# A change to a kernel

A Trainium2 kernel in raw Bass. Each change is traced through the code before it is run; then its result is given, and at the end why.

## The inputs

From the reference program:

~~~python
D_MODEL = 1024
BATCH = 1
SEQ = 512
DEPTH = 2
CHUNK = 64
Q_BLOCK = 128
EPS = 1e-6
SSD_HEAD_DIM = 64
SSD_WIDTH = D_MODEL // 2
SSD_HEADS = SSD_WIDTH // SSD_HEAD_DIM
SSD_GROUPS = 2
SSD_STATE = 64
CONV_WIDTH = 4
XBC_WIDTH = SSD_WIDTH + 2 * SSD_GROUPS * SSD_STATE
POOL_WINDOWS = (2, 4, 8, 16)
POOL_GROUPS = len(POOL_WINDOWS)
POOL_WIDTH = D_MODEL // 4
POOL_GROUP_DIM = POOL_WIDTH // POOL_GROUPS
SB_HEAD_DIM = 64
SB_WIDTH = D_MODEL // 4
SB_HEADS = SB_WIDTH // SB_HEAD_DIM
MIX_WIDTH = SSD_WIDTH + POOL_WIDTH + SB_WIDTH
IN_WIDTH = SSD_WIDTH + XBC_WIDTH + SSD_HEADS + POOL_WIDTH + 3 * SB_WIDTH
PEER_HEADS = 8
PEER_TOPK = 16
N_KEYS = 128
N_EXPERTS = N_KEYS * N_KEYS
PEER_QDIM = 256
PEER_HALF = PEER_QDIM // 2
PEER_BLOCK = 128
kernel_name = "hybrid_ssd_pool_stickbreak_peer"
_drawn_inputs = setup_inputs
def setup_inputs(seed: int = 0):
    key = jax.random.key(seed)
    ks = jax.random.split(key, 22)
    L, D = DEPTH, D_MODEL
    f32 = jnp.float32
    nrm = jax.random.normal
    dt0 = jnp.exp(jax.random.uniform(ks[9], (L, SSD_HEADS), f32,
                                     float(np.log(1e-3)), float(np.log(1e-1))))
    return {
        'x': nrm(ks[0], (BATCH, SEQ, D), f32),
        'c': nrm(ks[1], (BATCH, D), f32),
        'ada_w': nrm(ks[2], (L, D, 6 * D), f32) * (0.5 * D ** -0.5),
        'ada_b': nrm(ks[3], (L, 6 * D), f32) * 0.01,
        'mix_norm_g': 1.0 + 0.05 * nrm(ks[4], (L, D), f32),
        'ffn_norm_g': 1.0 + 0.05 * nrm(ks[5], (L, D), f32),
        'w_in': nrm(ks[6], (L, D, IN_WIDTH), f32) * D ** -0.5,
        'conv_w': nrm(ks[7], (L, CONV_WIDTH, XBC_WIDTH), f32) * CONV_WIDTH ** -0.5,
        'conv_b': nrm(ks[8], (L, XBC_WIDTH), f32) * 0.01,
        'dt_bias': dt0 + jnp.log(-jnp.expm1(-dt0)),
        'a_log': jnp.log(jax.random.uniform(ks[10], (L, SSD_HEADS), f32, 1.0, 16.0)),
        'd_skip': 1.0 + 0.05 * nrm(ks[11], (L, SSD_HEADS), f32),
        'ssd_norm_g': 1.0 + 0.05 * nrm(ks[12], (L, SSD_WIDTH), f32),
        'pool_w': nrm(ks[13], (L, POOL_GROUPS, POOL_GROUP_DIM, POOL_GROUP_DIM), f32) * POOL_GROUP_DIM ** -0.5,
        'pool_scale': 1.0 + 0.1 * nrm(ks[14], (L, POOL_WIDTH), f32),
        'w_out': nrm(ks[15], (L, MIX_WIDTH, D), f32) * MIX_WIDTH ** -0.5,
        'peer_wq': nrm(ks[16], (L, D, PEER_HEADS * PEER_QDIM), f32) * D ** -0.5,
        'peer_keys': nrm(ks[17], (L, PEER_HEADS, 2, N_KEYS, PEER_HALF), f32) * PEER_HALF ** -0.5,
        'peer_u': nrm(ks[18], (L, N_EXPERTS, D), f32) * D ** -0.5,
        'peer_v': nrm(ks[19], (L, N_EXPERTS, D), f32),
        'final_norm_g': 1.0 + 0.05 * nrm(ks[20], (D,), f32),
    }
def setup_inputs(seed=0):
    import zlib
    import numpy as np
    out = dict(_drawn_inputs(seed))
    spreads = {}
    factors = {'conv_b': 3.489}
    for name, (base, spread) in spreads.items():
        noise = np.random.default_rng([zlib.crc32(name.encode()), seed]).standard_normal(out[name].shape)
        drawn = base * np.exp(spread * noise) if base else spread * noise
        out[name] = jnp.asarray(drawn.astype(out[name].dtype))
    for name, factor in factors.items():
        out[name] = (out[name] * factor).astype(out[name].dtype)
    return out
~~~

## The kernel

This version passes the check below. Parts that the changes do not touch are left out, as marked.

~~~python
from contextlib import ExitStack
import concourse.bass as bass
from concourse import mybir
F32 = mybir.dt.float32
F32R = mybir.dt.float32r
U32 = mybir.dt.uint32
ALU = mybir.AluOpType
ACT = mybir.ActivationFunctionType
AX = mybir.AxisListType
P = 128
LAYERS = 2
D = 1024
KT = D // P
T = 512
NT = T // P
EPS = 1e-6
HEADS = 8
HD = 64
# ... lines 19 to 21 left out
N_IN = 18
# ... lines 23 to 27 left out
OUT0 = N_IN
WQ0 = OUT0 + N_OUT
# ... lines 30 to 33 left out
assert EV0 % 2 == 0 and U0 % 2 == 0 and WQ0 % 2 == 0 and OUT0 % 2 == 0
PAD = 16
PJW = PAD + T
ADA_SETS = 3
ADA_COLS = 2 * D
ADA_GROUPS = ADA_COLS // T
# ... lines 40 to 51 left out
TD = T - TG
# ... lines 53 to 79 left out
def stores_of(n):
    return [(c, part) for c in range(GSTORED) for part in range(STORES)
            if (c + 1) * CHUNK_QUADS - 1 in quads_of(n - part)]
# ... lines 83 to 119 left out
    def __init__(self, eng, sem, settled=None):
        self.eng, self.sem, self.settled, self.n = eng, sem, settled, 0
# ... lines 122 to 131 left out
def build(nc, xT, cT, final_g, adaw, wst, params, keysT, u_0, u_1, v_0, v_1, g_dram, a_dram, outT):
    u_rows, v_rows = (u_0, u_1), (v_0, v_1)
    ctx = ExitStack()
    with ctx:
        def sb(name, shape, dt=F32, where=ctx):
            return where.enter_context(nc.sbuf_tensor(name, shape, dt))
        def sem(name):
# ... lines 139 to 145 stand in the diff
        inv_count = sb("inv_count", [P, 2, PAD])
        htok2 = sb("htok2", [P, D])
        slot_of = sb("slot_of", [P, PH])
        token_of = sb("token_of", [P, EXTRA])
        x = sb("x", [P, KT, T])
# ... lines 151 to 156 left out
        over_h = ExitStack()
        vacc = sb("vacc", [P, D], where=over_h)
        vacc2 = sb("vacc2", [P, D], where=over_h)
        over_h.close()
        hH = sb("hH", [P, KT, T], F32R)
        hL = sb("hL", [P, KT, T], F32R)
# ... lines 163 to 170 left out
        def ada_place(n):
# ... lines 172 to 182 left out
            if n % 2 == 0:
                return nrm[:, :, :].rearrange("p a t -> p (a t)")
# ... lines 185 to 190 left out
        pools = ExitStack()
# ... lines 192 to 194 left out
        pools.close()
        mixer = ExitStack()
        pj = sb("pj", [P, N_IN, PJW], where=mixer)
        h32 = sb("h32", [P, KT, T], where=mixer)
        nrm = sb("nrm", [P, 4, T], where=mixer)
        start = ExitStack()
        first_ada = sb("first_ada", [P, 3, ADA_COLS], where=start)
        start.close()
        W4 = [T - P * i for i in range(NT)]
        O4 = [0, W4[0], 2 * W4[0], W4[0] + W4[1]]
        WA = sum(W4)
        scan = ExitStack()
        xbc = sb("xbc", [P, 6, T], where=scan)
        xdt = sb("xdt", [P, NT, T], where=scan)
        y_tok = sb("y_tok", [P, NT, T], where=scan)
        xdd = sb("xdd", [P, T], where=scan)
        b_tok = sb("b_tok", [P, NT, P], where=scan)
        cbm = sb("cbm", [P, 2, NT, P], where=scan)
        state = sb("state", [P, 4 * HD], where=scan)
        seg = sb("seg", [P, 2, T], where=scan)
        smat = sb("smat", [P, 2, T], where=scan)
        v_tok = sb("v_tok", [P, NT, 2 * P], where=scan)
        zs = [sb(f"zs{s}", [P, WA], where=scan) for s in range(2)]
        scan.close()
        early = ExitStack()
        sb("before_xdd", [P, 6 * T + 2 * NT * T], where=early)
        arg = [sb("arg0", [P, WA], where=early)]
        ez = [sb(f"ez{s}", [P, WA], where=early) for s in range(2)]
        early.close()
# ... lines 224 to 235 stand in the diff
            return tile.rearrange("p (a b) -> p a b", b=2 * P)[:, 0:5:2, 0:P], tile[:, O4[3]:O4[3] + P]
        router = ExitStack()
        sb("r_pad", [P, N_IN * PJW], where=router)
        sb("r_h32", [P, KT * T], where=router)
        sb("r_nrm", [P, 4 * T], where=router)
        keys = sb("keys", [P, SEGS, N_KEYS], where=router)
        qT = sb("qT", [P, 2, T], where=router)
# ... lines 243 to 255 left out
        router.close()
        r2 = ExitStack()
# ... lines 258 to 267 left out
        r2.close()
        r3 = ExitStack()
# ... lines 270 to 273 left out
        r3.close()
        last_gates = stage[1][:, :, :].rearrange("p e t -> p (e t)")[:, 0:N_KEYS * GLAST].rearrange("p (e t) -> p e t", e=N_KEYS)
        ex = ExitStack()
# ... lines 277 to 281 left out
        ex.close()
        late = ExitStack()
# ... lines 284 to 286 left out
        ada_row = [sb(f"ada_row{s}", [P, T], where=late) for s in range(2)]
        late.close()
        def row_place(n):
            return h32[:, 5 + n, :] if n in (1, 2) else ada_row[n % 2][:, :]
        before_att = ExitStack()
        sb("to_zs", [P, 28192], where=before_att)
        pooled = sb("pooled", [P, 2, T], where=before_att)
        dt_part = pooled[:, 0, :]
        before_att.close()
        banks = ctx.enter_context(nc.psum_tensor("banks", [P, 8, T], F32))
        bank = [banks[:, i, :] for i in range(8)]
        s_const = sem("const_ready")
# ... lines 299 to 375 left out
        s_pa = sem("early_out_taken")
        s_z = sem("att_scores_done")
        s_zp = sem("first_head_scores_placed")
        s_zv = sem("att_scores_ready")
# ... lines 380 to 385 stand in the diff
        s_wm = sem("att_weights_ready")
        s_ay = sem("att_out_done")
        s_ayv = sem("att_out_taken")
# ... lines 389 to 429 left out
        def _(sp):
            sp.dma_start(cond[:, :], cT).then_inc(s_cin, 16)
            for h in range(2):
                half = slice(h * KT // 2, (h + 1) * KT // 2)
# ... lines 434 to 464 left out
            for l in range(LAYERS):
                for n in range(0 if l > 0 else RAWS, STREAM):
# ... lines 467 to 469 left out
                    if n == OUT0 + 5:
# ... lines 471 to 494 left out
        def _(pool):
            for k in (0, 2, 4, 6):
                pool.dma_start(ada_place(k), adaw[0, k]).then_inc(s_ada0[k], 16)
# ... lines 498 to 504 stand in the diff
            pool.iota(inv_count[:, :, :], pattern=[[0, 2], [1, PAD]], base=1, channel_multiplier=0,
                      allow_small_or_imprecise_dtypes=True).then_inc(s_const, 1)
            pool.wait_ge(s_const, 7)
            pool.affine_select(out=ident[:, :], in_=ident[:, :], compare_op=ALU.not_equal, fill=1.0,
# ... lines 509 to 515 stand in the diff
            def load_ada(l, c):
                n = l * ADA_CHUNKS + c
                if n == KT:
                    pool.wait_ge(s_nrm, KT)
# ... lines 520 to 528 left out
            def lo(l, n):
                g = l * STREAM + n
                pool.wait_ge(s_tile, g - 1)
                pool.wait_ge(s_wh, g + 1)
                pool.tensor_tensor(w_lo[g % 2][:, :, :].rearrange("p a b -> p (a b)"), w_raw[:, g % RAWS, :],
                                   w_hi[g % 2][:, :, :].rearrange("p a b -> p (a b)").bitcast(F32),
                                   ALU.subtract).then_inc(s_wl, 1)
# ... lines 536 to 546 left out
            for l in range(LAYERS):
# ... lines 548 to 551 left out
                for n in range(POOL_LO0, POOL_LO1):
                    if n == POOL_LO0:
                        pool.wait_ge(s_wl, l * STREAM + n)
                    lo(l, n)
# ... lines 556 to 564 left out
        def _(act):
            steps = Steps(act, s_act)
            def hi(l, n):
                g = l * STREAM + n
                if g == LAYERS * STREAM:
                    return
                act.wait_ge(s_raw[g % RAWS], (g // RAWS + 1) * 16)
                if g >= 2:
                    act.wait_ge(s_tile, g - 1)
                nc.scalar.activation(w_hi[g % 2][:, :, :].rearrange("p a b -> p (a b)"), w_raw[:, g % RAWS, :],
                                     ACT.Copy).then_inc(s_wh, 1)
            def norm_square(k):
                nc.scalar.activation(h32[:, k, :], x[:, k, :], ACT.Square).then_inc(s_sq, 1)
            def seed_root(psum, c, eps, sem_out):
                steps.link(nc.scalar.activation(nrm[:, 0, c], psum, ACT.Ln, bias=eps))
                nc.scalar.activation(nrm[:, 2, c], nrm[:, 0, c], ACT.Exp, scale=-0.5).then_inc(sem_out, 1)
            def norm_root(m):
                act.wait_ge(s_ssum, m + 1)
                seed_root(bank[3][:, 0:P], slice(0, P), eps_x, s_root)
# ... lines 584 to 590 left out
            def ada_rows(at, i):
# ... lines 592 to 595 left out
                nc.scalar.activation(row_place(n), bank[ADA_BANK[at][i]][:, :], ACT.Copy).then_inc(s_arow, 1)
            act.wait_ge(s_cin, 16)
            nc.scalar.activation(tiny[:, 0, 0:KT], cond[:, :], ACT.Silu).then_inc(s_cond, 1)
            for l in range(LAYERS):
# ... lines 600 to 606 left out
                if l > 0:
                    hi(l, 1)
                if l == 0:
                    act.wait_ge(s_const, 16)
                norm_root(2 * l)
                if l == 0:
                    hi(0, 0)
                    ada_rows(0, 0)
                    hi(0, 1)
# ... lines 616 to 623 left out
                def att_exps(h):
                    act.wait_ge(s_zv, l * SCORES + h + 2)
                    if h >= 2:
                        act.wait_ge(s_nlk, l * 4 + h - 1)
                    else:
                        act.wait_ge(s_y, l * NT + NT)
                    steps.link(nc.scalar.activation(ez[h % 2][:, :], zs[h][:, :], ACT.Abs))
                    nc.scalar.activation(ez[h % 2][:, :], ez[h % 2][:, :], ACT.Exp, scale=-1.0).then_inc(s_ez, 1)
# ... lines 632 to 637 stand in the diff
                for n in range(N_IN - 1):
                    if n == 7:
                        act.wait_ge(s_acv, l + 1)
                        nc.scalar.activation(tiny[:, 9, :], tiny[:, 8, :], ACT.Exp)
# ... lines 642 to 645 left out
                    hi(l, n + 2)
# ... lines 647 to 649 left out
                    if n == 2:
                        act.wait_ge(s_dtg, l + 1)
                        nc.scalar.activation(dt_part, bank[4][:, :], ACT.Copy).then_inc(s_dtp, 1)
# ... lines 653 to 671 left out
                hi(l, OUT0 + 1)
# ... lines 673 to 676 left out
                seed_root(bank[1][:, 0:2 * P], slice(P, 3 * P), eps_y, s_yroot)
                act.wait_ge(s_pmv, l + 1)
                nc.scalar.activation(hH[:, 4:6, :], mixed[:, 4:6, :], ACT.Copy).then_inc(s_hh, 1)
                act.wait_ge(s_vt, l + 1)
                for j in range(2):
                    ins = nc.scalar.activation(v_tok[:, :, j * P:(j + 1) * P],
                                               bank[5 + j][:, :].rearrange("p (t c) -> p t c", t=NT), ACT.Copy)
# ... lines 684 to 687 left out
                for g in range(2):
                    act.wait_ge(s_ymix, l * 2 + g + 1)
                    nc.scalar.activation(hH[:, 2 * g:2 * g + 2, :], mixed[:, 2 * g:2 * g + 2, :], ACT.Copy).then_inc(s_hh, 1)
# ... lines 691 to 693 left out
                hi(l, OUT0 + 2)
                att_exps(3)
                nc.scalar.preload_act_table_set("natural_log")
# ... lines 697 to 709 stand in the diff
                hi(l, OUT0 + 7)
                act.wait_ge(s_rhs, l * RHS_PARTS + KT + 1)
                for k in range(KT - 1):
                    act.wait_ge(s_taken, l * TAKEN + OUT0 + k + 3)
                    norm_square(k)
                    if k == 3:
                        hi(l, WQ0)
                act.wait_ge(s_taken, l * TAKEN + WQ0 + 2)
                norm_square(KT - 1)
                hi(l, WQ0 + 1)
                norm_root(2 * l + 1)
                normed_hi(l, 1)
                for n in range(N_Q):
                    s = n % 2
                    hi(l, WQ0 + n + 2)
                    act.wait_ge(s_sc, l * N_Q + n + 1)
                    nc.scalar.activation(qT[:, s, :], bank[s][:, :], ACT.Copy).then_inc(s_taken, 1)
# ... lines 727 to 732 left out
                for n in range(N_KEYS):
                    for q in quads_of(n):
                        act.wait_ge(s_oh, l * QUADS + q + 1)
                        for t in range(QUAD):
                            oh = oneh[q % OH_SLOTS][:, 1, t, :]
                            ins = nc.scalar.activation(oh, oh, ACT.Copy, scale=idxT[:, 2, q * QUAD + t:q * QUAD + t + 1])
                        ins.then_inc(s_gh, 1)
                    hi(l, U0 + n + 2)
# ... lines 741 to 744 left out
                    if n == 1:
                        act.wait_ge(s_htr, l + 1)
                        for h in range(2):
                            nc.scalar.activation(htok[:, h * T:(h + 1) * T], bank[6 + h][:, :], ACT.Copy).then_inc(s_htv, 1)
                    if n == 2 * PICK_TILES + 1:
                        act.wait_ge(s_htr2, l + 1)
                        for h in range(2):
                            nc.scalar.activation(htok2[:, h * T:(h + 1) * T], bank[6 + h][:, :], ACT.Copy).then_inc(s_htv, 1)
# ... lines 753 to 756 left out
                    if 2 <= tt <= NT and m == 1:
                        act.wait_ge(s_rtt, l * (NT - 1) + tt - 1)
                        t0 = EXTRA if tt == 2 else 0
                        nc.scalar.activation(idxT[:, :, (tt - 2) * P - EXTRA + t0:(tt - 1) * P - EXTRA],
                                             bank[2][:, 0:3 * P].rearrange("p (a b) -> p a b", a=3)[:, :, t0:P],
                                             ACT.Copy).then_inc(s_idx, 1)
                    for q in quads_of(n):
# ... lines 764 to 768 left out
                        nc.scalar.activation(
                            home[:, :, i * QUAD:(i + 1) * QUAD].rearrange("p e t -> p t e"),
                            bank[2 + q % 2][:, :].rearrange("p (t e) -> p t e", t=QUAD),
                            ACT.Copy).then_inc(s_gv, 1)
                    for c, part in stores_of(n):
                        e = slice(part * STORE_KEYS, (part + 1) * STORE_KEYS)
# ... lines 775 to 777 left out
                    if n >= N_KEYS - 2:
                        b = n - (N_KEYS - 2)
                        act.wait_ge(s_cp, l * N_KEYS + b + 1)
                        nc.scalar.activation(c_hi[:, b, :], coef[:, b, :], ACT.Copy).then_inc(s_chi, 1)
                act.wait_ge(s_gd, l * GATHERS + UG)
                nc.scalar.activation(gcoef[:, :], gact[:, :], ACT.Gelu).then_inc(s_ga, 1)
                for b in range(N_KEYS):
                    if b + 2 < N_KEYS:
                        act.wait_ge(s_cp, l * N_KEYS + b + 3)
                        nc.scalar.activation(c_hi[:, (b + 2) % GROUP, :], coef[:, b % 2, :], ACT.Copy).then_inc(s_chi, 1)
                    if b < N_KEYS - 1:
                        hi(l, EV0 + b + 2)
# ... lines 790 to 795 left out
        def _(pe):
            mm = nc.tensor.matmul
            steps = Steps(pe, None, s_pset)
            def project(l, n, s, tokens=None):
                t = slice(0, T) if tokens is None else tokens
# ... lines 801 to 803 left out
                for k in range(KT):
                    for a, b in ((w_hi, hH), (w_hi, hL), (w_lo, hH)):
                        last = mm(bank[s][:, 0:t.stop - t.start], a[s][:, k, :], b[:, k, t],
# ... lines 807 to 809 left out
            def project_pair(l, n, rhs):
# ... lines 811 to 813 left out
                for k in range(KT):
                    pe.wait_ge(s_rhs, rhs + k + 1)
                    for s in range(2):
                        for a, b in ((w_hi, hH), (w_hi, hL), (w_lo, hH)):
                            last = mm(bank[s][:, :], a[s][:, k, :], b[:, k, :],
# ... lines 819 to 822 left out
            def norm_groups(m):
                for k in range(KT):
# ... lines 825 to 828 left out
                    for j in range(NT):
                        last = mm(bank[3][32 * j:32 * j + 32, 0:P], ones[:, 0:32], h32[:, k, j * P:(j + 1) * P],
                                  start=(k == 0), stop=(k == KT - 1))
                last.then_inc(s_ssum, 1)
            def root_rows(out, c):
                for j in range(NT):
                    last = mm(out[:, j * P:(j + 1) * P], ident[:, 32 * j:32 * j + 1].broadcast_to([P, P]),
                              nrm[:, 2, c:c + P], start=True, stop=True)
# ... lines 837 to 845 left out
            for l in range(LAYERS):
# ... lines 847 to 867 left out
                if l == 0:
                    for c in FIRST_ADA[0:3]:
                        ada_chunk(0, c)
                    pe.wait_ge(s_const, 11)
# ... lines 872 to 892 left out
                def dt_tokens():
                    pe.wait_ge(s_dtp, l + 1)
                    if l == 0:
                        pe.wait_ge(s_const, 16)
# ... lines 897 to 900 left out
                def decay_sums():
                    pe.wait_ge(s_dta, l + 1)
                    mm(bank[5][:, 64:96], tri_le[:, :], tiny[:, 7, :], start=True, stop=True)
                    mm(bank[5][:, 96:128], ones[:, :], tiny[:, 7, :], start=True, stop=True).then_inc(s_acs, 1)
# ... lines 905 to 917 left out
                def c_by_b():
# ... lines 919 to 921 left out
                    for g in range(2):
                        r = slice(64 * g, 64 * g + 64)
                        for tt in range(NT):
                            t = slice(tt * P, (tt + 1) * P)
                            last = mm(bank[5 - 2 * g][:, t], xbc[r, 4, t], xbc[r, 5, t], start=True, stop=True)
                        last.then_inc(s_cb, 1)
                def decay_rows(tt):
                    for g in range(2):
# ... lines 930 to 933 left out
                        for h in range(4):
                            last = mm(bank[2 if g == 0 else 6][:, h * P:(h + 1) * P],
                                      dta[:, tt, 4 * g + h:4 * g + h + 1].broadcast_to([P, P]), tri_le[:, :],
                                      start=True, stop=True)
                        last.then_inc(s_r, 1)
                def scan_step(tt):
# ... lines 940 to 944 left out
                    for g in range(2):
                        pe.wait_ge(s_sm, l * 8 + tt * 2 + g + 1)
                        for h in range(4):
                            hh = 4 * g + h
                            last = mm(bank[3][:, hh * HD:(hh + 1) * HD], smat[:, g, h * P:(h + 1) * P],
                                      xdt[:, tt, hh * HD:(hh + 1) * HD], start=True, stop=True)
                    if tt >= 1:
                        pe.wait_ge(s_st, l * 3 + tt)
                        for g in range(2):
                            r = slice(64 * g, 64 * g + 64)
                            last = mm(bank[4 + g][:, g * 256:(g + 1) * 256], xbc[r, 5, tt * P:(tt + 1) * P],
                                      state[r, :], start=True, stop=True)
                    if tt < NT - 1:
                        pe.wait_ge(s_xdd, l * 3 + tt + 1)
                        for g in range(2):
                            r = slice(64 * g, 64 * g + 64)
                            last = mm(bank[5][r, 0:256], b_tok[:, tt, r], xdd[:, g * 256:(g + 1) * 256],
# ... lines 962 to 971 left out
                def pool_mixed():
# ... lines 973 to 975 left out
                    for j in range(2):
                        last = mm(bank[2 + 4 * j][:, :], pw[:, j, :], pooled[:, j, :], start=True, stop=True)
                    last.then_inc(s_pm, 1)
                def score(h, i, b, o):
                    r = slice(64 * (h % 2), 64 * (h % 2) + 64)
                    j = h // 2 * PAIR
                    return mm(bank[b][:, o:o + W4[i]], pj[r, K0 + j, PAD + i * P:PAD + (i + 1) * P],
# ... lines 983 to 1035 left out
                            if i == NT - 1:
                                last.then_inc(s_z, 1)
                def att_sums(h, rows=range(NT)):
                    pe.wait_ge(s_nlk, l * 4 + h + 1)
# ... lines 1040 to 1051 stand in the diff
                    for h in range(2):
                        pe.wait_ge(s_wm, l * 4 + 2 * p + h + 1)
                    if p == 0:
                        pe.wait_ge(s_zv, l * SCORES + 4)
                    for i in range(NT):
                        for h in range(2):
                            last = mm(bank[ATT_OUT[p]][64 * h:64 * h + 64, i * P:T],
                                      v_tok[:, i, (2 * p + h) * HD:(2 * p + h + 1) * HD],
                                      arg[h][:, O4[i]:O4[i] + W4[i]], start=(i == 0), stop=(i == NT - 1))
                            if i == NT - 1:
                                last.then_inc(s_ay, 1)
                def out_blocks(o, first, ks, t0):
                    for k in range(len(ks)):
                        b = o * len(ks) + k
                        t, c = OUT0 + t0 + b // KT, b % KT
# ... lines 1067 to 1069 left out
                        for a, r in ((w_hi, hH), (w_hi, hL), (w_lo, hH)):
                            last = mm(bank[o % 2][:, :], a[t % 2][:, c, :], r[:, ks[k], :],
# ... lines 1072 to 1077 left out
                def out_early(o):
                    if o >= 2:
                        pe.wait_ge(s_pa, l * N_OUT + o - 1)
                    out_blocks(o, True, range(0, EARLY_K), 0)
                def out_late(o):
                    if o < 2:
                        pe.wait_ge(s_pa, l * N_OUT + N_OUT - 1 + o)
                    else:
                        pe.wait_ge(s_taken, l * TAKEN + OUT0 + o + 1)
# ... lines 1087 to 1097 left out
                for g in range(2):
                    for k in range(2):
                        for j in range(NT):
                            last = mm(bank[1][32 * j:32 * j + 32, g * P:(g + 1) * P], ones[:, 0:32],
# ... lines 1102 to 1116 left out
                steps.settle()
                out_early(0)
                att_scores()
                out_early(1)
# ... lines 1121 to 1130 stand in the diff
                pe.wait_ge(s_rhs, l * RHS_PARTS + KT + 1)
                for o in range(N_OUT):
                    out_late(o)
                norm_groups(2 * l + 1)
# ... lines 1135 to 1142 left out
                def scores(n, s):
                    pe.wait_ge(s_taken, l * TAKEN + n + (WQ0 + 3))
                    pe.wait_ge(s_scv, l * N_Q + n + 1)
                    for tt in range(NT):
                        last = mm(bank[2 + s][:, tt * P:(tt + 1) * P], qT[:, s, tt * P:(tt + 1) * P],
# ... lines 1148 to 1159 left out
                def u_tile(n, s):
                    project(l, U0 + n, s, tokens=slice(TG, T))
# ... lines 1162 to 1172 left out
                def extra_rows():
                    pe.wait_ge(s_rt, l * (NT - 1) + 1)
                    mm(bank[3][:, 0:3 * HK], spread[0:32, :],
# ... lines 1176 to 1204 left out
                def gate_tiles(i, tiles):
                    for j in range(tiles):
                        u_tile(i * GATE_LOOP + (GATE0 + j), j % 2)
                        for u in quads_of(GATE0 + j):
# ... lines 1209 to 1211 left out
                            for t in range(QUAD):
                                last = mm(bank[2 + u % 2][:, t * P:(t + 1) * P], oneh[u % OH_SLOTS][:, 0, t, :],
# ... lines 1214 to 1218 left out
                for n in range(GATE0 + loops * GATE_LOOP, GATE1):
                    u_tile(n, n % 2)
                    for u in quads_of(n):
# ... lines 1222 to 1224 left out
                        for t in range(QUAD):
                            last = mm(bank[2 + u % 2][:, t * P:(t + 1) * P], oneh[u % OH_SLOTS][:, 0, t, :],
# ... lines 1227 to 1231 left out
                def v_block(b, j, first=False, final=False):
# ... lines 1233 to 1235 left out
                    for k in (2, 3, 4, 5, 6, 7, 0, 1) if first else range(KT):
                        if first and k < 2:
                            pe.wait_ge(s_taken, l * TAKEN + TAKEN + 1 + k)
                        for w, c in ((w_hi, c_hi), (w_hi, c_lo), (w_lo, c_hi)):
                            last = mm(bank[k][:, TG:T], w[j % 2][:, k, :], c[:, j, :],
                                      start=(first and w is w_hi and c is c_hi), stop=(final and w is w_lo))
                        if final:
# ... lines 1243 to 1245 left out
                            last = mm(bank[k][:, P:TG], vacc2[:, k * P:(k + 1) * P], token_of[:, :], start=True, stop=True)
# ... lines 1247 to 1262 left out
        def _(dve):
# ... lines 1264 to 1266 left out
            def lo(l, n):
                g = l * STREAM + n
                if g == LAYERS * STREAM or g == LAYERS * STREAM + 1:
                    return
                if g >= 2:
                    dve.wait_ge(s_tile, g - 1)
                dve.wait_ge(s_wh, g + 1)
                v.tensor_tensor(w_lo[g % 2][:, :, :].rearrange("p a b -> p (a b)"), w_raw[:, g % RAWS, :],
                                w_hi[g % 2][:, :, :].rearrange("p a b -> p (a b)").bitcast(F32),
                                ALU.subtract).then_inc(s_wl, 1)
# ... lines 1277 to 1280 left out
            def normed(m):
                dve.wait_ge(s_root, m + 1)
                inv_root(bank[3][:, 0:P], D, slice(0, P)).then_inc(s_nroot, 1)
            def modulated(l, which):
# ... lines 1285 to 1290 left out
                for k in range(KT):
                    dve.wait_ge(s_hh, l * HI_PARTS + (which * (KT + 5) + k + 1))
                    v.scalar_tensor_tensor(hL[:, k, :], h32[:, k, :], mod[:, 3 * which, k:k + 1],
                                           hH[:, k, :].bitcast(F32), ALU.add, ALU.subtract).then_inc(s_rhs, 1)
                    if k + 2 < KT:
                        scaled(k + 2)
            dve.wait_ge(s_const, 11)
            for j, p0, w in ((0, 0, 2), (0, 64, 4), (1, 0, 8), (1, 64, 16)):
                ins = v.tensor_scalar(inv_count[p0:p0 + 64, j, :], inv_count[p0:p0 + 64, j, :], float(w), None, ALU.min)
            ins.then_inc(s_const, 1)
            dve.wait_ge(s_const, 12)
            v.reciprocal(inv_count[:, :, :], inv_count[:, :, :]).then_inc(s_const, 1)
            dve.wait_ge(s_const, 13)
            v.reduce_sum(dt_sum, ident[:, :].rearrange("p (j r) -> p r j", j=4)[:, 0:HEADS, :], AX.X).then_inc(s_const, 1)
            v.reduce_sum(slot_of[:, :], ident[:, :].rearrange("p (s j) -> p s j", s=PH), AX.X)
            v.reduce_sum(token_of[:, :], ident[:, :].rearrange("p (s j) -> p j s", s=PH), AX.X)
            v.memset(eps_x, D * EPS).then_inc(s_const, 1)
            v.memset(eps_y, 2 * P * EPS).then_inc(s_const, 1)
            v.memset(tiny[:, 15, 0:1], 0.0).then_inc(s_gate, 1)
            for l in range(LAYERS):
# ... lines 1311 to 1370 left out
                def decay_diffs():
# ... lines 1372 to 1374 left out
                    v.tensor_tensor(q(10), bank[5][:, 96:128], q(8), ALU.subtract).then_inc(s_acv, 1)
# ... lines 1376 to 1382 left out
                def cb_masked():
                    for g in range(2):
                        dve.wait_ge(s_cb, l * 2 + g + 1)
                        v.tensor_tensor(cbm[:, g, :, :], bank[5 - 2 * g][:, :].rearrange("p (t c) -> p t c", t=NT),
                                        tri_le[:, :].unsqueeze(1).broadcast_to([P, NT, P]), ALU.mult).then_inc(s_cbv, 1)
                def segments(tt):
                    for g in range(2):
# ... lines 1390 to 1392 left out
                        sums = tiny[:, 8, tt * HEADS + 4 * g:tt * HEADS + 4 * g + 4].unsqueeze(2).broadcast_to([P, 4, P])
                        link(v.tensor_tensor(seg[:, g, :].rearrange("p (h c) -> p h c", h=4),
                                             bank[2 if g == 0 else 6][:, :].rearrange("p (h c) -> p h c", h=4),
                                             sums, ALU.subtract))
# ... lines 1397 to 1404 left out
                def scan_matrix(tt):
# ... lines 1406 to 1409 left out
                    for g in range(2):
                        dve.wait_ge(s_exp, l * 8 + tt * 2 + g + 1)
                        v.tensor_tensor(smat[:, g, :].rearrange("p (h c) -> p h c", h=4),
                                        seg[:, g, :].rearrange("p (h c) -> p h c", h=4),
                                        cbm[:, g, tt, :].unsqueeze(1).broadcast_to([P, 4, P]), ALU.mult).then_inc(s_sm, 1)
                def scan_taken(tt):
                    dve.wait_ge(s_y, l * NT + tt + 1)
                    if tt < NT - 1:
                        for g in range(2):
                            r = slice(64 * g, 64 * g + 64)
                            st = state[r, :].rearrange("p (h c) -> p h c", c=HD)
                            gain = bank[5][r, 0:256].rearrange("p (h c) -> p h c", c=HD)
                            if tt == 0:
                                ins = v.tensor_copy(st, gain)
                            else:
                                total = tiny[r, 13, tt * HEADS + 4 * g:tt * HEADS + 4 * g + 4].unsqueeze(2).broadcast_to([64, 4, HD])
# ... lines 1426 to 1431 left out
                    else:
                        for g in range(2):
                            c = slice(g * 256, (g + 1) * 256)
# ... lines 1435 to 1438 left out
                def zs_from(h, places, rows):
                    for i in rows:
                        b, o = places[i]
                        ins = v.tensor_copy(zs[h][:, O4[i]:O4[i] + W4[i]], bank[b][:, o:o + W4[i]])
                    return ins
                def averaged(p0, j, src):
                    r = slice(p0, p0 + 64)
                    v.tensor_tensor(pooled[r, j, 0:PAD], src[r, j, PAD:2 * PAD], inv_count[r, j, :], ALU.mult)
                    return v.tensor_scalar(pooled[r, j, PAD:], src[r, j, 2 * PAD:], inv_count[r, j, PAD - 1:PAD], None, ALU.mult)
                for n in range(N_IN):
# ... lines 1449 to 1483 left out
                    else:
                        lo(l, n + 2)
# ... lines 1486 to 1497 left out
                    if n == 11:
# ... lines 1499 to 1502 left out
                        v.tensor_tensor(pooled[:, :, :], pooled[:, :, :], xp[:, :, PAD:], ALU.subtract).then_inc(s_pool, 1)
# ... lines 1504 to 1515 left out
                def att_keep(h):
                    dve.wait_ge(s_lg, l * 4 + h + 1)
                    lk = nlk[h % 2]
                    link(v.scalar_tensor_tensor(lk[:, :], zs[h][:, :], 0.0, ez[h % 2][:, :],
                                                ALU.max, ALU.add))
# ... lines 1521 to 1526 stand in the diff
                    link(v.tensor_tensor(w, zs[h][:, :], att_psum(h), ALU.add))
                    three, one = diagonal(w)
                    v.tensor_scalar(three, three, 0.0, None, ALU.min)
                    v.tensor_scalar(one, one, 0.0, None, ALU.min).then_inc(s_arg, 1)
                def att_masked(h):
                    dve.wait_ge(s_w, l * 4 + h + 1)
                    three, one = diagonal(arg[h % 2][:, :])
                    v.tensor_tensor(three, three, tri_lt[:, :].unsqueeze(1).broadcast_to([P, 3, P]), ALU.mult)
# ... lines 1535 to 1538 left out
                def y_root():
                    dve.wait_ge(s_yroot, l + 1)
                    inv_root(bank[1][:, 0:2 * P], 2 * P, slice(P, 3 * P)).then_inc(s_ynroot, 1)
# ... lines 1542 to 1547 left out
                def mixed_low(part, a, b):
                    dve.wait_ge(s_hh, l * HI_PARTS + (KT + part))
                    return v.tensor_tensor(hL[:, a:b, :], mixed[:, a:b, :], hH[:, a:b, :].bitcast(F32), ALU.subtract)
                def out_part(k, n, in_tile, sem_out):
                    if in_tile:
                        dve.wait_ge(s_tile, l * STREAM + OUT0 + n)
# ... lines 1554 to 1557 left out
                def early_taken(k):
                    if k % 4 == 3:
                        out_part(k, 3 * (k // 4 + 1), True, s_pa)
                    else:
                        out_part(k, k // 4 * 3 + k % 4 + 1, False, s_pa)
# ... lines 1563 to 1570 left out
                lo(l, OUT0 + 1)
# ... lines 1572 to 1587 left out
                early_taken(0)
# ... lines 1589 to 1591 left out
                link(v.scalar_tensor_tensor(gs[:, 1, :], mod[:, 4, :], 1.0, pcol("g_ffn"), ALU.add, ALU.mult))
                link(v.tensor_scalar(gs[:, 1, :], gs[:, 1, :], float(D) ** 0.5, None, ALU.mult))
                early_taken(1)
                lo(l, OUT0 + 2)
# ... lines 1596 to 1613 stand in the diff
                lo(l, OUT0 + 6)
                early_taken(7)
                lo(l, OUT0 + 7)
                for k in range(N_OUT):
                    late_taken(k)
                lo(l, WQ0)
                lo(l, WQ0 + 1)
# ... lines 1621 to 1623 left out
                link(v.tensor_tensor(h32[:, :, 0:TG], h32[:, :, 0:TG], mod[:, 3, :].unsqueeze(2).broadcast_to([P, KT, TG]),
                                     ALU.add))
                v.tensor_copy(spread[:, :].rearrange("p (s j) -> p s j", s=PH),
                              ident[:, 0:EXTRA].unsqueeze(1).broadcast_to([P, PH, EXTRA]))
                v.tensor_copy(htok2[:, :].rearrange("p (k s j) -> p k s j", k=KT, s=PH),
                              h32[:, :, P:TG].unsqueeze(2).broadcast_to([P, KT, PH, EXTRA])).then_inc(s_hsh, 1)
# ... lines 1630 to 1636 left out
                lo(l, WQ0 + 2)
                for n in range(N_Q + 1):
                    first = second = 0
                    if n < N_Q - 1:
                        lo(l, WQ0 + n + 3)
# ... lines 1642 to 1683 left out
                def one_hots(q):
# ... lines 1685 to 1688 left out
                    v.tensor_tensor(oneh[q % OH_SLOTS][:, :, :, :], iota[:, :].unsqueeze(1).unsqueeze(1).broadcast_to(full),
                                    idxT[:, 0:2, q * QUAD:(q + 1) * QUAD].unsqueeze(3).broadcast_to(full),
# ... lines 1691 to 1694 left out
                for tt in range(NT):
# ... lines 1696 to 1701 left out
                    link(v.tensor_tensor(cand[:, :, :].rearrange("p h (a b) -> p h a b", a=TOPK),
                                         tv[:, :, 0, :].unsqueeze(3).broadcast_to(full),
                                         second_at.unsqueeze(2).broadcast_to(full), ALU.add))
# ... lines 1705 to 1710 left out
                    v.tensor_tensor(bestv[:, :, :], bestv[:, :, :],
                                    gsum[:, 0, :].unsqueeze(2).broadcast_to([P, PH, TOPK]),
                                    ALU.subtract).then_inc(s_shift, 1)
# ... lines 1714 to 1717 left out
                    for a in range(2):
                        pk = pick[:, :, :]
                        pk4 = pick[:, :, :].rearrange("p (h k) j -> p h k j", h=PH)
                        link(v.tensor_tensor(pk, pos_at[:, a, :].unsqueeze(2).broadcast_to([P, HK, TOPK]),
                                             iota[:, 0:TOPK].unsqueeze(1).broadcast_to([P, HK, TOPK]), ALU.is_equal))
                        link(v.tensor_tensor(pk4, pk4, rows_at[:, :, a, :].unsqueeze(2).broadcast_to(full), ALU.mult))
# ... lines 1724 to 1730 left out
                    ins = v.tensor_tensor(gate.rearrange("p (h k) -> p h k", h=PH), bestv[:, :, :],
                                          gsum[:, 1, :].unsqueeze(2).broadcast_to([P, PH, TOPK]), ALU.mult)
# ... lines 1733 to 1739 left out
                def extra_gathers():
# ... lines 1741 to 1743 left out
                    link(v.tensor_tensor(own.rearrange("p (a s) r -> p a s r", a=3),
                                         bank[3][:, 0:3 * HK].rearrange("p (a s r) -> p a s r", a=3, s=PH),
                                         slot_of[:, :].unsqueeze(1).unsqueeze(3).broadcast_to([P, 3, PH, EXTRA]), ALU.mult))
# ... lines 1747 to 1764 left out
                def coef_low(b):
                    dve.wait_ge(s_chi, l * N_KEYS + b + 1)
                    v.tensor_tensor(c_lo[:, b % GROUP, :], coef[:, b % 2, :], c_hi[:, b % GROUP, :].bitcast(F32),
                                    ALU.subtract).then_inc(s_coef, 1)
# ... lines 1769 to 1882 left out
~~~

## The check

Each version is built for the chip and then run in the instruction-level simulator with its race detector on. The run must end, and the outputs must be finite and agree with the reference within bounds. A version can fail by a data race, a semaphore race, a deadlock, NaN or inf, wrong values, a read of memory that it has not written, or a refusal by the build. The simulator fills memory that was never written with NaN and refuses most reads of bytes that still belong to an earlier tile.

## Change 1, to the kernel above

~~~diff
--- before.py
+++ after.py
@@ -139,7 +139,7 @@
             return ctx.enter_context(nc.semaphore(name))
         ident = sb("ident", [P, P])
         tri_le = sb("tri_le", [P, P])
-        neg_ge = sb("neg_ge", [P, P])
+        neg_ge = sb("neg_ge", [P, P], F32R)
         tri_lt = sb("tri_lt", [P, P])
         ones = sb("ones", [P, P])
         iota = sb("iota", [P, P])
@@ -224,12 +224,26 @@
         sb("to_xdt", [P, 6 * T], where=mixer)
         nlk = [sb("nlk0", [P, WA], where=mixer)]
         mixer.close()
+        split = ExitStack()
+        sb("before_v_tok", [P, 6 * T + 2 * NT * T + T + NT * P + 2 * NT * P + 4 * HD + 4 * T], where=split)
+        sb("over_v_tok", [P, NT * 2 * P], where=split)
+        nlk_hi = {h: sb(f"nlk_hi{h}", [P, WA], F32R, where=split) for h in (2, 3)}
+        split.close()
+        split = ExitStack()
+        sb("before_nlk0", [P, 6 * T], where=split)
+        nlk_lo = {2: sb("nlk_lo2", [P, WA], F32R, where=split)}
+        split.close()
+        split = ExitStack()
+        sb("before_ez1", [P, 6 * T + 2 * NT * T + 2 * WA], where=split)
+        nlk_lo[3] = sb("nlk_lo3", [P, WA], F32R, where=split)
+        split.close()
         raw_rows = pj[:, 0:Z0, :].rearrange("p a t -> p (a t)")
         arg.append(raw_rows[:, 0:WA])
         zs += [raw_rows[:, WA:2 * WA], raw_rows[:, 2 * WA:3 * WA]]
         nlk.append(pj[:, Z0:Z0 + 4, :].rearrange("p a t -> p (a t)")[:, 0:WA])
         mixer.close()
         mixed = h32
+        ge_first = nrm[:, 0, 0:P]
         def att_psum(h):
             return banks[:, ATT_FROM[h % 2]:ATT_FROM[h % 2] + 3, :].rearrange("p a t -> p (a t)")[:, 0:WA]
         def diagonal(tile):
@@ -380,6 +394,8 @@
         s_ez = sem("att_exps_ready")
         s_lg = sem("att_log_ready")
         s_nlk = sem("att_keep_ready")
+        s_nh = sem("att_keep_high_ready")
+        s_nl = sem("att_keep_low_ready")
         s_cum = sem("att_sums_done")
         s_arg = sem("att_exponent_ready")
         s_w = sem("att_exp_ready")
@@ -498,7 +514,7 @@
             pool.memset(ones[:, :], 1.0).then_inc(s_const, 1)
             pool.memset(ident[:, :], 0.0).then_inc(s_const, 1)
             pool.memset(tri_le[:, :], 1.0).then_inc(s_const, 1)
-            pool.memset(neg_ge[:, :], -1.0).then_inc(s_const, 1)
+            pool.memset(ge_first[:, :], -1.0).then_inc(s_const, 1)
             pool.memset(tri_lt[:, :], 1.0).then_inc(s_const, 1)
             pool.iota(iota[:, :], pattern=[[1, P]], base=0, channel_multiplier=0,
                       allow_small_or_imprecise_dtypes=True).then_inc(s_const, 1)
@@ -509,7 +525,7 @@
                                base=0, pattern=[[-1, P]], channel_multiplier=1).then_inc(s_const, 1)
             pool.affine_select(out=tri_le[:, :], in_=tri_le[:, :], compare_op=ALU.is_ge, fill=0.0,
                                base=0, pattern=[[1, P]], channel_multiplier=-1).then_inc(s_const, 1)
-            pool.affine_select(out=neg_ge[:, :], in_=neg_ge[:, :], compare_op=ALU.is_ge, fill=0.0,
+            pool.affine_select(out=neg_ge[:, :], in_=ge_first[:, :], compare_op=ALU.is_ge, fill=0.0,
                                base=0, pattern=[[-1, P]], channel_multiplier=1).then_inc(s_const, 1)
             pool.affine_select(out=tri_lt[:, :], in_=tri_lt[:, :], compare_op=ALU.is_gt, fill=0.0,
                                base=0, pattern=[[1, P]], channel_multiplier=-1).then_inc(s_const, 1)
@@ -632,6 +648,9 @@
                 def att_logs(h):
                     act.wait_ge(s_ez, l * 4 + h + 1)
                     nc.scalar.activation(ez[h % 2][:, :], ez[h % 2][:, :], ACT.Ln, bias=ones[:, 0:1]).then_inc(s_lg, 1)
+                def keep_high(h):
+                    act.wait_ge(s_nlk, l * 4 + h + 1)
+                    nc.scalar.activation(nlk_hi[h][:, :], nlk[h % 2][:, :], ACT.Copy).then_inc(s_nh, 1)
                 def tile_copy(n):
                     scale = HD ** -0.5 if n in (Q0, Q0 + PAIR) else 1.0
                     nc.scalar.activation(pj[:, n, PAD:PJW], bank[n % 2][:, :], ACT.Copy, scale=scale).then_inc(s_taken, 1)
@@ -697,13 +716,15 @@
                 att_logs(2)
                 att_logs(3)
                 root_table()
+                hi(l, OUT0 + 3)
+                keep_high(2)
                 act.wait_ge(s_ayv, l * 2 + 1)
                 nc.scalar.activation(hH[:, 6, :], mixed[:, 6, :], ACT.Copy).then_inc(s_hh, 1)
-                hi(l, OUT0 + 3)
+                hi(l, OUT0 + 4)
+                keep_high(3)
+                hi(l, OUT0 + 5)
                 att_weights(2)
-                hi(l, OUT0 + 4)
                 att_weights(3)
-                hi(l, OUT0 + 5)
                 act.wait_ge(s_ayv, l * 2 + 2)
                 nc.scalar.activation(hH[:, 7, :], mixed[:, 7, :], ACT.Copy).then_inc(s_hh, 1)
                 hi(l, OUT0 + 6)
@@ -1040,12 +1061,17 @@
                     if h >= 2:
                         pe.wait_ge(s_zv, l * SCORES + h + 2)
                         pe.wait_ge(s_ayv, l * 2 + 1)
+                        pe.wait_ge(s_nl, l * 2 + h - 1)
                     for i in rows:
                         b, o = ATT_BANK[h % 2][i]
                         for j in range(i, NT):
-                            last = mm(bank[b][:, o + (j - i) * P:o + W4[i]],
-                                      neg_ge[:, :] if j == i else neg_ge[:, 0:1].broadcast_to([P, P]),
-                                      nlk[h % 2][:, O4[j]:O4[j] + W4[j]], start=(j == i), stop=(j == NT - 1))
+                            sign = neg_ge[:, :] if j == i else neg_ge[:, 0:1].broadcast_to([P, P])
+                            out, part = bank[b][:, o + (j - i) * P:o + W4[i]], slice(O4[j], O4[j] + W4[j])
+                            if h < 2:
+                                last = mm(out, sign.bitcast(F32), nlk[h][:, part], start=(j == i), stop=(j == NT - 1))
+                            else:
+                                mm(out, sign, nlk_hi[h][:, part], start=(j == i), stop=False)
+                                last = mm(out, sign, nlk_lo[h][:, part], start=False, stop=(j == NT - 1))
                     if rows[-1] == NT - 1:
                         last.then_inc(s_cum, 1)
                 def att_out(p):
@@ -1121,10 +1147,10 @@
                 att_out(0)
                 out_early(2)
                 out_early(3)
+                out_early(4)
                 att_sums(2)
-                out_early(4)
+                out_early(5)
                 att_sums(3)
-                out_early(5)
                 out_early(6)
                 att_out(1)
                 out_early(7)
@@ -1521,6 +1547,9 @@
                     three, one = diagonal(lk[:, :])
                     v.tensor_tensor(three, three, tri_lt[:, :].unsqueeze(1).broadcast_to([P, 3, P]), ALU.mult)
                     v.tensor_tensor(one, one, tri_lt[:, :], ALU.mult).then_inc(s_nlk, 1)
+                def keep_low(h):
+                    dve.wait_ge(s_nh, l * 2 + h - 1)
+                    v.tensor_tensor(nlk_lo[h][:, :], nlk[h % 2][:, :], nlk_hi[h][:, :].bitcast(F32), ALU.subtract).then_inc(s_nl, 1)
                 def att_arg(h):
                     dve.wait_ge(s_cum, l * 4 + h + 1)
                     w = arg[h % 2][:, :]
@@ -1596,18 +1625,20 @@
                 att_taken(0)
                 att_keep(2)
                 early_taken(2)
+                lo(l, OUT0 + 3)
                 att_keep(3)
+                keep_low(2)
+                early_taken(3)
+                lo(l, OUT0 + 4)
                 mixed_low(4, 6, 7)
-                lo(l, OUT0 + 3)
-                early_taken(3)
+                keep_low(3)
+                early_taken(4)
                 att_arg(2)
                 att_masked(2)
-                lo(l, OUT0 + 4)
-                early_taken(4)
+                lo(l, OUT0 + 5)
+                early_taken(5)
                 att_arg(3)
                 att_masked(3)
-                lo(l, OUT0 + 5)
-                early_taken(5)
                 early_taken(6)
                 att_taken(1)
                 mixed_low(5, 7, 8).then_inc(s_rhs, 1)
~~~

### Trace

1. The hunks in order.
 - `neg_ge` becomes F32R.
 - Four tiles are added: `nlk_hi[2]`, `nlk_hi[3]`, `nlk_lo[2]`, `nlk_lo[3]`, each [P, 1280] F32R. They sit behind pads in three `split` stacks, opened after `mixer.close()`.
 - `ge_first = nrm[:, 0, 0:P]` is a staging view. Pool memsets it and `affine_select` reads it.
 - New semaphores are `s_nh` and `s_nl`.
 - ACT gains `keep_high`, and the `hi` calls move.
 - PE `att_sums` for h of 2 or 3 uses hi and lo parts and waits on `s_nl`. `out_early(4)` and `out_early(5)` move ahead.
 - DVE gains `keep_low`; `lo` and `early_taken` are reordered.

2. Staging in `nrm`. Pool memsets `ge_first` among the first seven `s_const` increments, and `pool.wait_ge(s_const, 7)` precedes the selects. The next printed writer of those words is `seed_root` in `norm_root(0)`, on ACT. ACT first runs `act.wait_ge(s_const, 16)`, and 16 is past the selects' 11. Could an early ada chunk land in `nrm`? The printed `n % 2 == 0` branch cannot serve chunks 0, 2, 4 and 6 together. Chunk 8 waits for `s_nrm`. Lines 172 to 182 are left out, so nothing more is claimed here.

3. The F32R operands. `neg_ge` holds only 0 and -1. The parts are written as F32R by ACT and DVE, as `w_hi` and `w_lo` are. The h < 2 path bitcasts the sign to F32 against an F32 `nlk`, so the types pair up. The Trainium skill does not say anything against a zero-step fp32r stationary operand.

4. Semaphore counts. `keep_high(2)` and `keep_high(3)` raise `s_nh` to 2l+1 and 2l+2. `keep_low(h)` waits for `l * 2 + h - 1`, which gives 2l+1 and 2l+2. `att_sums(h)` waits on `s_nl` with the same arithmetic. The values match in both layers.

5. Order for deadlock.
 - ACT: `hi(OUT0+3)`, `keep_high(2)`, Copy of mixed 6, `hi(+4)`, `keep_high(3)`, `hi(+5)`.
 - DVE: `att_keep(2)`, `early_taken(2)`, `lo(+3)`, `att_keep(3)`, `keep_low(2)`, `early_taken(3)`, `lo(+4)`, `mixed_low(4, 6, 7)`, `keep_low(3)`, `early_taken(4)`, `att_arg(2)`.
 - PE: `out_early(2)` to `out_early(4)`, `att_sums(2)`, `out_early(5)`, `att_sums(3)`.
 - `att_sums(2)` needs `keep_low(2)`, which precedes `early_taken(3)`. `att_arg(2)` follows `early_taken(4)`, whose matmuls precede `att_sums(2)`. No cycle appears in the printed lines.

6. Addresses, in words per partition. Let A be where `pj` starts. `pj` is 18 × 528 = 9504, `h32` is 4096 and `nrm` is 2048. The scan tiles therefore start at B = A + 15648. Within scan, `v_tok` is at B+11520, `zs0` at B+12544 and `zs1` at B+13824. The `split` pad "before_v_tok" is 3072 + 4096 + 512 + 512 + 1024 + 256 + 2048 = 11520, and "over_v_tok" adds 1024. The sum 12544 reaches `zs0` only if the stack stands at B.

7. Where does the stack stand? The order is `nlk = [sb("nlk0", ..., where=mixer)]`, `mixer.close()`, then `split = ExitStack()`. The close releases `pj`, `h32` and `nrm` as well, so allocation resumes at A. Two later places confirm this. `router` opens with pads of `N_IN * PJW`, `KT * T` and `4 * T` to get from A to B. `to_zs` is 28192 = 15648 + 12544. The second `mixer.close()`, after `nlk.append`, finds an empty stack. So the new tiles lie 15648 words below their intended place.

8. What they cover.
 - `nlk_hi[2]`: A+12544 to A+13824. `h32` starts at A+9504, so this begins at its word 3040: the last 32 words of row 5, all of rows 6 and 7, then `nrm` words 0 to 224.
 - `nlk_hi[3]`: `nrm` words 224 to 1504.
 - `nlk_lo[2]`: A+3072 to A+4352. `zs[3]` is `raw_rows[:, 2560:3840]`, so its words 512 to 1280 are covered.
 - `nlk_lo[3]`: A+9728 to A+11008, which is `h32` words 224 to 1504, rows 0 to 2.
 - `mixed = h32`, so live attention output is among these bytes.

9. Does a wait separate the ACT accesses? ACT runs `nc.scalar.activation(nlk_hi[h][:, :], nlk[h % 2][:, :], ACT.Copy).then_inc(s_nh, 1)` for h = 2, writing all of `mixed[:, 6, :]`. The next instructions are `act.wait_ge(s_ayv, l * 2 + 1)` and `activation(hH[:, 6, :], mixed[:, 6, :], ACT.Copy)`. `s_ayv` comes from DVE's `att_taken(0)`, which precedes `att_keep(2)`, so it is raised before `keep_high(2)` starts and says nothing about its completion. ACT never waits on `s_nh`, and no `steps.link` lies between. The Trainium skill's VectorE page records stale same-engine reads without a semaphore, including a ScalarE accumulator output used as the next op's `scale`. The kernel's own `seed_root` and `att_exps` link just such pairs. This write followed by a read of the same bytes is unordered.

10. A second possible race. `nlk[1]` starts at `pj` tile `Z0`. `raw_rows` must hold 3840 words, so `Z0` is at least 8. At 8, `nlk[1]` starts at A+4224, and `keep_low(2)` on DVE writes its first 128 words while `keep_high(3)` on ACT reads them, with no wait between. The value of `Z0` is left out, so this is only supporting evidence.

11. Values, if no race were reported. `att_taken(0)`'s row 6 is replaced by log-keep parts before `hH` takes it. `att_arg(3)` adds `zs[3]` after `keep_low(2)` has overwritten 768 of its words. On a chip the results would be finite but wrong.

12. Weighing. Semaphore counts and staging hold on the printed lines. The early `mixer.close()` misplaces all four tiles. The first consequence met is ACT overwriting `mixed[:, 6, :]` and reading it at once with no wait on the write, on every schedule and already in layer 0. The race detector should report that before the outputs are compared. A refused read of row 6, whose bytes then belong to `nlk_hi[2]`, is the alternative if ACT's in-order queue counts as ordering.

Verdict before the run: it fails with a data race (chance of passing: 4 in 100).

### Result

The version failed with a data race.

~~~text
RaceCondition: Single-core race (core 0)
READ(h32) without proper synchronization with prior op WRITE(nlk_hi2) which is Activation instruction #107, but this READ is only synchronized with Activation instructions through #104.
Prior Instruction I-5290 : ACT Activation wait:S[att_keep_ready]>=3 out=[dt.float32r@nlk_hi2_set:[[1280, 128], [1, 1280]]] in=[dt.float32@nlk0_set:[[1280, 128], [1, 1280]], 0, 1, 0] func=ActivationFunctionType.Copy  update:S[att_keep_high_ready]++1
Current Instruction I-5292 : ACT Activation wait:S[att_out_taken]>=1 out=[dt.float32r@hH_set+3072:[[4096, 128], [1, 512]]] in=[dt.float32@h32_set+3072:[[4096, 128], [1, 512]], 0, 1, 0] func=ActivationFunctionType.Copy  update:S[rhs_hi_ready]++1
~~~

## Trying a fix

Steps 7 to 9 found this fault: #107 (I-5290) writes `nlk_hi2` over row 6 of `h32`, which I-5292 reads at +3072, synchronized only through #104. All three `split` stacks must open at B: close only the nlk0 reservation before them, and leave `mixer` to its later close.

~~~diff
--- before.py
+++ after.py
@@ -222,7 +222,8 @@
         ez = [sb(f"ez{s}", [P, WA], where=early) for s in range(2)]
         early.close()
-        sb("to_xdt", [P, 6 * T], where=mixer)
-        nlk = [sb("nlk0", [P, WA], where=mixer)]
-        mixer.close()
+        keep = ExitStack()
+        sb("to_xdt", [P, 6 * T], where=keep)
+        nlk = [sb("nlk0", [P, WA], where=keep)]
+        keep.close()
         split = ExitStack()
         sb("before_v_tok", [P, 6 * T + 2 * NT * T + T + NT * P + 2 * NT * P + 4 * HD + 4 * T], where=split)
~~~

The tiles move to `zs0`, `zs1`, `nlk0` and `ez1`, whose printed uses end before `keep_high` or `keep_low` writes them; `nlk_lo2` is an elementwise in-place subtraction. Their highest end stays within that of `zs1`, and the second `mixer.close()` still releases B for `router`. The printed reordering shows no cycle. The remaining risk is a left-out load or settled count that the early race hid, so a pass is more likely than not. Chance of passing: 80 in 100.

The patched version passed the check.

The pass confirms that, with the stack at B, neither the reported race nor another one shows; the patched version was not run on a chip. The patch cures the fault: only the placement changes, no wait is added, and nothing of the change is given up. The forecast's "still releases B for `router`" is inexact: that close releases down to A, and the pads of `router` reach B. The calls of `att_arg(0)` and `att_arg(1)` are left out, so that `zs0` and `zs1` are free by then was likely, not printed. The new order of `hi`, `lo` and `out_early` passed only together with the rest.

## Why change 1 failed

By the message's rule, queue order on ACT does not order a write before a read of the same bytes. Before the change no such order was needed here: between the two `mixer.close()` calls only views of `pj` were taken, so the early release did no harm.

A chip would be harmed too (not run): by the printed order `s_nlk` places the write after `att_taken(0)`, so row 6 is replaced whatever the timing. `mixed_low(4, 6, 7)` reads that row on DVE after `keep_low(2)` has waited for the write.

The trace in hindsight. The prediction of a data race was right. Step 7 decided it, and the message bears out step 8's overlap on row 6 and step 9's pair. Step 10 rested on the unprinted `Z0`, and step 11's wrong values were not reached by a run. Step 2 left part of the staging open, and the patched version keeps that staging and passes. The patched version lacks the overlaps of steps 10 and 11, since `nlk_lo[2]` lies on `nlk0`'s place there and `nlk_hi[2]` on `zs[0]`'s.

To carry over. When a change places new tiles by pads inside nested allocation stacks, recompute where the stack stands at that line, noting which stack was closed just before, and list the live buffers under the result.
